# A change to a kernel

A Trainium2 kernel in raw Bass. Each change is traced through the code before it is run; then its result is given, and at the end why.

## The inputs

From the reference program:

~~~python
D_MODEL = 1024
BATCH = 1
SEQ = 512
DEPTH = 1
D_MIX = D_MODEL
GDN_HEADS = 4
GDN_DK = 128
GDN_DV = 128
GDN_QK = GDN_HEADS * GDN_DK
GDN_V = GDN_HEADS * GDN_DV
GDN_CONV = 4
GDN_CHUNK = 64
CF_CH = D_MIX - GDN_V
CF_KERNEL = 31
N_EXPERTS = 32
TOP_K = 4
D_FF = D_MODEL
SWIGLU_LIMIT = 7.0
SWIGLU_ALPHA = 1.702
MOE_BLOCK = 128
NORM_EPS = 1e-6
OFF_Q = 0
OFF_K = OFF_Q + GDN_QK
OFF_V = OFF_K + GDN_QK
OFF_Z = OFF_V + GDN_V
OFF_B = OFF_Z + GDN_V
OFF_A = OFF_B + GDN_HEADS
OFF_CF = OFF_A + GDN_HEADS
IN_COLS = OFF_CF + 2 * CF_CH
kernel_name = "hybrid_gdn_conformer_moe_block"
_drawn_inputs = setup_inputs
def setup_inputs(seed: int = 0) -> dict:
    key = jax.random.key(seed)
    ks = jax.random.split(key, 20)
    f32 = jnp.float32
    nrm = lambda k, shape, sc: jax.random.normal(k, shape, f32) * sc
    return {
        "x": jax.random.normal(ks[0], (BATCH, SEQ, D_MODEL), f32),
        "attn_norm_w": 1.0 + nrm(ks[1], (DEPTH, D_MODEL), 0.02),
        "w_in": nrm(ks[2], (DEPTH, D_MODEL, IN_COLS), D_MODEL ** -0.5),
        "gdn_conv_w": nrm(ks[3], (DEPTH, GDN_CONV, 2 * GDN_QK + GDN_V), GDN_CONV ** -0.5),
        "gdn_a_log": jnp.log(jax.random.uniform(ks[4], (DEPTH, GDN_HEADS), f32, 1.0, 16.0)),
        "gdn_dt_bias": nrm(ks[5], (DEPTH, GDN_HEADS), 0.1),
        "gdn_norm_w": 1.0 + nrm(ks[6], (DEPTH, GDN_DV), 0.02),
        "cf_dw_w": nrm(ks[7], (DEPTH, CF_KERNEL, CF_CH), CF_KERNEL ** -0.5),
        "cf_dw_b": nrm(ks[8], (DEPTH, CF_CH), 0.02),
        "cf_ln_w": 1.0 + nrm(ks[9], (DEPTH, CF_CH), 0.02),
        "cf_ln_b": nrm(ks[10], (DEPTH, CF_CH), 0.02),
        "w_out": nrm(ks[11], (DEPTH, D_MIX, D_MODEL), D_MIX ** -0.5),
        "ffn_norm_w": 1.0 + nrm(ks[12], (DEPTH, D_MODEL), 0.02),
        "w_router": nrm(ks[13], (DEPTH, D_MODEL, N_EXPERTS), D_MODEL ** -0.5),
        "b_router": nrm(ks[14], (DEPTH, N_EXPERTS), 0.01),
        "w_gate_up": nrm(ks[15], (DEPTH, N_EXPERTS, D_MODEL, 2 * D_FF), D_MODEL ** -0.5),
        "b_gate_up": nrm(ks[16], (DEPTH, N_EXPERTS, 2 * D_FF), 0.02),
        "w_down": nrm(ks[17], (DEPTH, N_EXPERTS, D_FF, D_MODEL), D_FF ** -0.5),
        "b_down": nrm(ks[18], (DEPTH, N_EXPERTS, D_MODEL), 0.02),
        "final_norm_w": 1.0 + nrm(ks[19], (D_MODEL,), 0.02),
    }
def setup_inputs(seed=0):
    import zlib
    import numpy as np
    out = dict(_drawn_inputs(seed))
    spreads = {}
    factors = {'gdn_dt_bias': 4.383, 'b_gate_up': 5.714, 'b_down': 6.606, 'final_norm_w': 2.831}
    for name, (base, spread) in spreads.items():
        noise = np.random.default_rng([zlib.crc32(name.encode()), seed]).standard_normal(out[name].shape)
        drawn = base * np.exp(spread * noise) if base else spread * noise
        out[name] = __import__('jax').numpy.asarray(drawn.astype(out[name].dtype))
    for name, factor in factors.items():
        out[name] = (out[name] * factor).astype(out[name].dtype)
    return out
~~~

## The kernel

This version passes the check below. Parts that the changes do not touch are left out, as marked.

~~~python
from contextlib import ExitStack
import concourse.bass as bass
from concourse import mybir
F32 = mybir.dt.float32
I32 = mybir.dt.int32
BF16 = mybir.dt.bfloat16
ALU = mybir.AluOpType
ACT = mybir.ActivationFunctionType
AX_X = mybir.AxisListType.X
P = 128
CHUNK = 64
TOP_K = 4
EPS = 1e-6
LIMIT = 7.0
ALPHA = 1.702
GROUP = 32
GROUPS = 4
CAP = GROUP * GROUPS
STAGES = 4
def block_kernel(nc, x, attn_norm_w, w_in, gdn_conv_w, gdn_a_log, gdn_dt_bias, gdn_norm_w, cf_dw_w, cf_dw_b,
                 cf_ln_w, cf_ln_b, w_out, ffn_norm_w, w_router, b_router, w_gate_up, b_gate_up, w_down,
                 b_down, final_norm_w, out):
    _, SEQ, D = x.shape
    H = gdn_a_log.shape[1]
    DK = gdn_norm_w.shape[1]
    QK = H * DK
    CF = cf_dw_w.shape[2]
    TAPS = cf_dw_w.shape[1]
    CONV = gdn_conv_w.shape[1]
    E = w_router.shape[2]
    T = SEQ // P
    KC = D // P
    CT = CF // P
    TH = T * H
    HALF = D // 2
    QD = D // 4
    PAD = TAPS - 1
    OFF_Z = 3 * QK
    OFF_BA = OFF_Z + QK
    OFF_CF = OFF_BA + 2 * H
    SLOT = 2 * D
    NR_ROWS = SEQ + P
    ROUNDS_MAX = -(-SEQ // CAP)
# ... lines 44 to 48 left out
    with ExitStack() as ctx:
        def sb(name, cols, dt=F32):
            return ctx.enter_context(nc.sbuf_tensor(name, [P, cols], dt))
        def sem(name):
            return ctx.enter_context(nc.semaphore(name))
        ring = sb("ring", 8 * SLOT)
        dslots = sb("dslots", 4 * SLOT)
# ... lines 56 to 76 left out
        def view(t, start, *dims):
            n = 1
            for d in dims:
                n *= d
            v = t[:, start:start + n]
            names = "abcd"[:len(dims)]
            if len(dims) > 1:
                v = v.rearrange(f"p ({' '.join(names)}) -> p {' '.join(names)}",
                                **{names[i]: dims[i] for i in range(1, len(dims))})
            return v
# ... lines 87 to 118 left out
        LEVELS = [1, 2, 4, 8, 16, 32]
# ... lines 120 to 130 left out
        def take(*dims):
            n = 1
            for d in dims:
                n *= d
            v = view(small, off[0], *dims)
            off[0] += n
            return v
        PT = take(CT, 52)
# ... lines 139 to 150 left out
        slot_gate = take(STAGES, GROUPS)
# ... lines 152 to 159 left out
        S = view(sqbuf, 0, H, P)
# ... lines 161 to 168 left out
        GT = vbuf[0:E, :]
# ... lines 170 to 178 left out
        actT = view(intra, CAP * 8, GROUPS, 2, P)
        yb = view(rows, 0, GROUPS, QD)
        finw = rows[:, D:2 * D]
        fin = view(hbuf, 0, T, D)
        bank = [ctx.enter_context(nc.psum_tensor(f"bank{i}", [P, 512], F32)) for i in range(8)]
        xn_dram = nc.dram_tensor("xn_rows", [NR_ROWS, D], F32, kind="Internal").ap()
        acc_dram = nc.dram_tensor("acc_rows", [NR_ROWS, D], F32, kind="Internal").ap()
# ... lines 186 to 189 left out
        slot_in = [sem(f"slot_in{i}") for i in range(12)]
# ... lines 191 to 213 left out
        uw_done, uw_ready = sem("uw_done"), sem("uw_ready")
        cacc_ready, mean_done, xc_ready, csq_ready, var_done, crs_ready, cy_ready, cth_ready, cmix_ready = (
            sem(n) for n in ("cacc_ready", "mean_done", "xc_ready", "csq_ready", "var_done", "crs_ready",
                             "cy_ready", "cth_ready", "cmix_ready"))
        ws_done, vn_ready, su_done, s_ready, o_done, o_copied = (sem(n) for n in (
            "ws_done", "vn_ready", "su_done", "s_ready", "o_done", "o_copied"))
        osq_ready, oss_ready, ors_ready, mix_ready, mix_turned, mixT_ready = (sem(n) for n in (
            "osq_ready", "oss_ready", "ors_ready", "mix_ready", "mix_turned", "mixT_ready"))
        op_done, x2_ready, rstd2_ready, xn_ready, xn_turned, xnT_ready = (sem(n) for n in (
            "op_done", "x2_ready", "rstd2_ready", "xn_ready", "xn_turned", "xnT_ready"))
        lgT_done, lgT_copied, lg_done, mx_ready, ex_ready, gate_ready = (sem(n) for n in (
            "lgT_done", "lgT_copied", "lg_done", "mx_ready", "ex_ready", "gate_ready"))
        pos_done, route_ready = sem("pos_done"), sem("route_ready")
        gt_done, gt_copied, bd_done, acc_ready = (sem(n) for n in ("gt_done", "gt_copied", "bd_done", "acc_ready"))
        hot_ready, idx_done, idx_ready, gathered, xt_done, xt_ready = (sem(n) for n in (
            "hot_ready", "idx_done", "idx_ready", "gathered", "xt_done", "xt_ready"))
        gu_used, hid_ready, ht_done, g2_ready, sg_ready, act_ready = (sem(n) for n in (
            "gu_used", "hid_ready", "ht_done", "g2_ready", "sg_ready", "act_ready"))
        d_used, y_ready, scattered = sem("d_used"), sem("y_ready"), sem("scattered")
        fss_ready, fin_ready, pool_step, landed = (sem(n) for n in ("fss_ready", "fin_ready", "pool_step",
                                                                    "landed"))
        half_read, router_ready, rows_known = sem("half_read"), sem("router_ready"), sem("rows_known")
        class Own:
            def __init__(self, eng, s):
                self.eng, self.s, self.n = eng, s, 0
            def mark(self, ins):
                ins.then_inc(self.s, 1)
                self.n += 1
            def settle(self):
                self.eng.wait_ge(self.s, self.n)
        TILES = [("cf", i // 2, i % 2) for i in range(2 * CT)]
        TILES += [("qkv", i // 3, i % 3) for i in range(3 * H)]
        TILES += [("z", t, 0) for t in range(T)]
        NT = len(TILES)
        Q0 = 2 * CT
        Z0 = Q0 + 3 * H
        CF_A, CF_B = OFF_CF, OFF_CF + CF
        UNITS = [CF_A, CF_B, CF_A + 256, CF_B + 256, 0, QK, 2 * QK, 256, QK + 256, 2 * QK + 256]
        UNIT_OF = {}
# ... lines 253 to 256 left out
        NU = len(UNITS) + 2
        LAST_TILE = {}
# ... lines 259 to 261 left out
        GDN_STEPS = 16
        XX_STEPS = 2 * len(LEVELS) - 1
        PER_SLOT = [5, 5, 6]
        def gdn_of(s):
            if s < Q0 + 4 or s >= Q0 + 4 + 3 * H:
                return None, []
            h, k = divmod(s - Q0 - 4, 3)
            a = sum(PER_SLOT[:k])
            return h, list(range(a, a + PER_SLOT[k]))
        def unit_ap(u):
            return view(ring, (u % 8) * SLOT, KC, 256) if u < NU - 2 else view(ring, (u % 8) * SLOT, 4, 512)
        def tokens_left(engine, i):
            return engine.value_load(left[0:1, bass.ds(i, 1)], min_val=0, max_val=SEQ)
        def visits_less_two(engine):
            return engine.value_load(n_iter[0:1, 0:1], min_val=E - 2, max_val=E * ROUNDS_MAX - 2)
        def bank_of(s):
            return bank[s % 3]
        PAIRS = [(bank[0], bank[1]), (bank[2], bank[7])]
        block = ctx.enter_context(nc.Block())
        @block.sync
        def _(sp):
# ... lines 283 to 290 left out
            for u in range(NU):
# ... lines 292 to 295 left out
                else:
                    c = 4 * (u - NU + 2)
                    src = win[:, c:c + 4, OFF_Z:OFF_Z + QK]
                sp.dma_start(unit_ap(u), src).then_inc(slot_in[u % 8], 16)
            for i in range(4):
                sp.wait_ge(proj_done, LAST_TILE[4 + i] + 1)
                sp.dma_start(view(ring, (4 + i) * SLOT, 2, D), wout[:, 2 * i:2 * i + 2, :]).then_inc(
                    slot_in[4 + i], 16)
            def gate_up(i, c):
                e = i % E
                sp.dma_start(view(ring, c * SLOT, SLOT), w_gate_up[0, e, c * P:(c + 1) * P, :]).then_inc(
                    slot_in[c], 16)
            def down(i, u):
                e = i % E
                sp.dma_start(view(dslots, u * SLOT, 2, D),
                             w_down[0, e, 2 * u * P:(2 * u + 2) * P, :].rearrange("(c p) n -> p c n", p=P)
                             ).then_inc(slot_in[8 + u], 16)
            sp.wait_ge(proj_done, NT)
            for t in range(T):
# ... lines 315 to 330 left out
            with sp.Fori(2, m + 2) as i:
# ... lines 332 to 334 left out
                for u in range(4):
                    sp.wait_ge(d_used, (i - 1) * 4 + u + 1)
                    down(i - 1, u)
            for u in range(4):
                sp.wait_ge(gu_used, m * KC + (KC + 2 * u + 2))
                sp.dma_start(view(ring, u * SLOT, 2, D),
                             w_down[0, E - 1, 2 * u * P:(2 * u + 2) * P, :].rearrange("(c p) n -> p c n", p=P)
                             ).then_inc(slot_in[u], 16)
            sp.wait_ge(scattered, m * (16 * GROUPS) + 32 * GROUPS)
            sp.wait_ge(acc_out, 16 * T)
            for t in range(T):
# ... lines 346 to 351 left out
        def _(pool):
            own = Own(pool, pool_self)
            def sel(v, pattern, base, ch, op=ALU.is_ge):
                own.mark(nc.gpsimd.affine_select(out=v, in_=v, compare_op=op, fill=0.0, base=base,
                                                 pattern=pattern, channel_multiplier=ch))
                own.settle()
# ... lines 358 to 408 left out
            def square(h, part):
                n = 2 * h + part
                pool.wait_ge(silu_ready, 3 * h + part + 1)
                if n >= 2:
                    pool.wait_ge(norm_ready, n - 1)
                src = (qT, kT)[part][h % 2]
                nc.gpsimd.tensor_tensor(sq[n % 2], src, src, ALU.mult).then_inc(sq_ready, 1)
            def mask_decays(h):
                bc = lambda m: m.rearrange("p (o c) -> p o c", o=1).to_broadcast([P, T, P])
                pool.wait_ge(dec_ready, 2 * h + 1)
                nc.gpsimd.tensor_tensor(Dm, Dm, bc(strict), ALU.mult).then_inc(dmask_ready, 1)
                pool.wait_ge(dec_ready, 2 * h + 2)
                nc.gpsimd.tensor_tensor(DT, DT, bc(triu), ALU.mult).then_inc(dmask_ready, 1)
# ... lines 422 to 444 left out
            def fetch_rows(now, stage, copies):
                nc.gpsimd.tensor_copy(now[:, :], idx[:, bass.ds(stage * GROUPS, GROUPS)]).then_inc(rows_known, 1)
                pool.wait_ge(rows_known, copies)
                pool.sem_inc(pool_step, 1)
            def gather(g):
                pool.indirect_dma_start(out=xg[:, g, :], out_offset=None, in_=xn_q,
                                        in_offset=bass.IndirectOffsetOnAxis(ap=idx_in[:, g:g + 1], axis=0),
                                        bounds_check=None).then_inc(gathered, 16)
            def scatter(g):
                pool.indirect_dma_start(out=acc_q,
                                        out_offset=bass.IndirectOffsetOnAxis(ap=idx_out[:, g:g + 1], axis=0),
                                        in_=yb[:, g, :], in_offset=None,
                                        compute_op=ALU.add).then_inc(scattered, 16)
            def idle(k, done):
                pool.dma_start(spare[0:1, k * H:(k + 1) * H], gdn_dt_bias[0:1, :]).then_inc(done, 16)
            def full_or_idle(i, full, empty):
                tokens = tokens_left(pool, i)
                with pool.If(tokens > 2 * GROUP):
                    full(2)
                    with pool.If(tokens > 3 * GROUP):
                        full(3)
                    with pool.Else():
                        empty(3)
                with pool.Else():
                    empty(2)
                    empty(3)
# ... lines 471 to 484 left out
            m = visits_less_two(pool)
            pool.sem_inc(landed, 1)
            pool.wait_ge(idx_ready, 3)
            pool.wait_ge(xt_done, 2)
            fetch_rows(idx_in, 2, 3)
            for g in range(GROUPS):
                gather(g)
            with pool.Fori(1, m + 2) as i:
                pool.wait_ge(idx_ready, i + 3)
                pool.wait_ge(xt_done, i + 2)
                pool.sem_inc(pool_step, 1)
                fetch_rows(idx_in, (i + 2) % STAGES, i * 2 + 2)
                for g in range(2):
                    gather(g)
                full_or_idle(i + 2, gather, lambda g: idle(g - 2, gathered))
                pool.wait_ge(y_ready, i + 1)
                pool.sem_inc(pool_step, 1)
                fetch_rows(idx_out, (i - 1) % STAGES, i * 2 + 3)
                for g in range(2):
                    scatter(g)
                full_or_idle(i - 1, scatter, lambda g: idle(g, scattered))
                pool.wait_ge(scattered, i * (16 * GROUPS))
                pool.sem_inc(landed, 1)
            pool.wait_ge(y_ready, m + 3)
            pool.sem_inc(pool_step, 1)
            fetch_rows(idx_out, (E - 1) % STAGES, m * 2 + 6)
            for g in range(GROUPS):
                scatter(g)
            pool.wait_ge(gathered, m * (16 * GROUPS) + 64 * GROUPS)
            pool.wait_ge(scattered, m * (16 * GROUPS) + 32 * GROUPS)
        @block.scalar
        def _(act):
            own = Own(act, act_self)
            A = nc.scalar.activation
            act.preload_act_table_set("natural_log_exp_and_others")
            act.dma_start(prow[0:TAPS, :], cf_dw_w[0]).then_inc(param_in, 16)
            act.dma_start(wab, win[:, :, OFF_BA:OFF_BA + 2 * H]).then_inc(gate_in, 16)
            act.dma_start(dtb, gdn_dt_bias[0:1, :].to_broadcast([P, H])).then_inc(gate_in, 16)
            act.dma_start(nA, gdn_a_log[0:1, :].to_broadcast([P, H])).then_inc(gate_in, 16)
            act.wait_ge(consts_ready, 1)
            for t in range(T):
                act.wait_ge(x_in[t], 16)
                own.mark(A(zrows[:, (t % 2) * D:(t % 2) * D + D], xr[:, t, :], ACT.Square,
                           accum_out=ssx[:, t:t + 1]))
                own.settle()
                own.mark(A(rstdx[:, t:t + 1], ssx[:, t:t + 1], ACT.Ln, bias=epst, scale=1.0 / D))
                own.settle()
                A(rstdx[:, t:t + 1], rstdx[:, t:t + 1], ACT.Exp, scale=-0.5).then_inc(rstdx_ready, 1)
            act.dma_start(bgu_rows, b_gate_up[0]).then_inc(bias_in, 16)
            act.dma_start(router, w_router[0].rearrange("(c p) e -> p c e", p=P)).then_inc(wr_in, 16)
# ... lines 535 to 537 left out
            for c in range(0, KC, 2):
                act.wait_ge(x_turned, c + 1)
                A(hT[:, c, :], bank[c][:, :], ACT.Copy, scale=PT[:, c % CT, 46 + c // CT:47 + c // CT]
                  ).then_inc(h_act, 1)
            act.wait_ge(ab_done, 1)
            A(ab_sb, bank[3][:, :], ACT.Copy).then_inc(ab_copied, 1)
            act.wait_ge(ab_turned, 1)
            act.wait_ge(gate_in, 48)
            act.wait_ge(ab_dve, 1)
            A(thb, view(bank[4], 0, T, 2 * H)[:, :, 0:H], ACT.Tanh, scale=0.5).then_inc(ab_act, 1)
            act.preload_act_table_set("natural_log_exp_and_others")
            own.mark(A(nA, nA, ACT.Exp))
# ... lines 550 to 557 left out
            def tile_copy(s):
                kind, a, b = TILES[s]
                if kind == "cf":
                    if b == 1:
# ... lines 562 to 564 left out
                        if a == 0:
                            act.wait_ge(ab_turned, 1)
                        A(th[a % 2], bank_of(s)[:, :], ACT.Tanh, scale=0.5).then_inc(proj_act, 1)
                elif kind == "qkv":
                    i = 3 * a + b
                    act.wait_ge(proj_done, s + 1)
                    if i >= 2:
                        act.wait_ge(conv_ready, i - 1)
                    A(preb[i % 2][:, CONV - 1:], bank_of(s)[:, :], ACT.Copy).then_inc(proj_act, 1)
                else:
                    act.wait_ge(proj_done, s + 1)
                    act.wait_ge(silu_ready, 3 * H)
                    if a >= 1:
                        act.wait_ge(proj_dve, CT + a)
                    A(th[1], bank_of(s)[:, :], ACT.Tanh, scale=0.5).then_inc(proj_act, 1)
            def tile_tanh(s):
                kind, a, b = TILES[s]
                if kind != "qkv":
                    return
                i = 3 * a + b
                act.wait_ge(conv_ready, i + 1)
                dst = (qT[a % 2], kT[a % 2], vT)[b]
                if i >= 1:
                    act.wait_ge(silu_ready, i)
                if i == 0:
                    act.wait_ge(proj_dve, CT)
                A(th[1], dst, ACT.Tanh, scale=0.5).then_inc(tanh_ready, 1)
            def tile_rs(s):
                kind, a, b = TILES[s]
                if kind != "qkv" or b == 2:
                    return
                n = 2 * a + b
                act.wait_ge(ssum_done, n + 1)
                v = sq[n % 2]
                own.mark(A(v, bank[3 + b][:, :], ACT.Ln, bias=epst, scale=0.25))
                own.settle()
                A(v, v, ACT.Exp, scale=-0.5).then_inc(rs_ready, 1)
            def gdn(h, k):
                if k == 0:
# ... lines 604 to 611 left out
                if k == GDN_STEPS - 1:
                    act.wait_ge(uw_done, h + 1)
                    A(uval[:, h, :, :], view(bank[3], 0, T, P), ACT.Copy).then_inc(uw_ready, 1)
                    w = view(bank[4], 0, T, 2, CHUNK)
                    d = wqT[:, h, :, :].rearrange("p (t f) c -> p t f c", f=2)
                    A(d[:, :, 0, 0:CHUNK], w[:, :, 0, :], ACT.Copy).then_inc(uw_ready, 1)
                    A(d[:, :, 1, CHUNK:P], w[:, :, 1, :], ACT.Copy).then_inc(uw_ready, 1)
            for s in range(NT + 1):
                h, steps = gdn_of(s)
# ... lines 621 to 629 left out
                if s == 5:
                    act.wait_ge(bias_turned, 1)
                    A(bgu.rearrange("p a b -> p (a b)"), bank[5][:, :], ACT.Copy).then_inc(bias_ready, 1)
            act.wait_ge(a_ready, H)
            act.dma_start(normrow, gdn_norm_w[0:1, :].to_broadcast([P, P])).then_inc(late_in, 16)
            act.preload_act_table_set("natural_log_exp_and_others")
            def conf_rstd():
                crs = vbuf[:, :]
                act.wait_ge(var_done, 1)
                act.wait_ge(kv_ready, H)
                own.mark(A(crs, bank[0][:, :], ACT.Ln, bias=epst, scale=1.0 / CF))
                own.settle()
                A(crs, crs, ACT.Exp, scale=-0.5).then_inc(crs_ready, 1)
            def o_copy(n):
                t, f = divmod(n, 2)
                ob, b = (CHUNK, 0) if f == 0 else (0, CHUNK)
                act.wait_ge(o_done, n + 1)
                if t >= 2:
                    act.wait_ge(mix_turned, t - 1)
                A(osb[t % 2][b:b + CHUNK, :, :], view(bank[3 + n % 2], 0, H, P)[ob:ob + CHUNK, :, :],
                  ACT.Copy).then_inc(o_copied, 1)
            def o_rstd(t):
                act.wait_ge(oss_ready, t + 1)
                if t >= 1:
                    act.wait_ge(mix_ready, t)
                own.mark(A(rsl, rso, ACT.Ln, bias=epst, scale=1.0 / DK))
                own.settle()
                A(rsl, rsl, ACT.Exp, scale=-0.5).then_inc(ors_ready, 1)
            def mixT_copy(t):
                act.wait_ge(mix_turned, t + 1)
                if t >= 2:
                    act.wait_ge(op_done, t - 1)
                A(mixT[t % 2], view(bank[6], 0, H, P), ACT.Copy).then_inc(mixT_ready, 1)
            def x2_rstd(t):
                act.wait_ge(x2_ready, t + 1)
                own.mark(A(zrows[:, 0:D], x2[:, t, :], ACT.Square, accum_out=ss2[:, t:t + 1]))
                own.settle()
                own.mark(A(rstd2[:, t:t + 1], ss2[:, t:t + 1], ACT.Ln, bias=epst, scale=1.0 / D))
                own.settle()
                A(rstd2[:, t:t + 1], rstd2[:, t:t + 1], ACT.Exp, scale=-0.5).then_inc(rstd2_ready, 1)
            def xnT_copy(t):
                act.wait_ge(xn_turned, t + 1)
                if t >= 2:
                    act.wait_ge(lgT_done, t - 1)
                A(xnT[t % 2][:, 0:4, :], view(bank[3], 0, 4, P), ACT.Copy)
                A(xnT[t % 2][:, 4:8, :], view(bank[4], 0, 4, P), ACT.Copy).then_inc(xnT_ready, 1)
            def lgT_copy(t):
                act.wait_ge(lgT_done, t + 1)
                if t >= 1:
                    act.wait_ge(lg_done, t)
                A(lgT, bank[5][:, 0:P], ACT.Copy).then_inc(lgT_copied, 1)
            def top_exp(t):
                act.wait_ge(mx_ready, t + 1)
                A(e4, e4, ACT.Exp, accum_out=sums[:, 0:1]).then_inc(ex_ready, 1)
# ... lines 684 to 719 left out
            act.wait_ge(gt_done, 1)
            A(GT, bank[7][0:E, :], ACT.Copy).then_inc(gt_copied, 1)
            def xT_copy(v):
                act.wait_ge(xt_done, v)
                A(xT[:, 0:2, :, :], view(bank[6], 0, 2, 2, P), ACT.Copy)
                A(xT[:, 2:4, :, :], view(bank[7], 0, 2, 2, P), ACT.Copy).then_inc(xt_ready, 1)
            xT_copy(1)
            act.wait_ge(route_ready, 1)
            m = visits_less_two(act)
            def hid_copy():
                for g in range(GROUPS):
                    A(hid[:, g, :], bank[g][:, :], ACT.Copy).then_inc(hid_ready, 1)
            def results(stage):
                gates = slot_gate.rearrange("p s g -> p (s g)")
                for g in range(GROUPS):
                    ins = A(yb[:, g, :], bank[4 + g // 2][:, (g % 2) * QD:(g % 2 + 1) * QD], ACT.Copy,
                            scale=gates[:, bass.ds(stage * GROUPS + g, 1)])
                ins.then_inc(y_ready, 1)
            def sigmoid_gate(visit):
                act.wait_ge(g2_ready, visit)
                A(sg, g2, ACT.Sigmoid, scale=ALPHA).then_inc(sg_ready, 1)
            act.sem_inc(y_ready, 1)
            act.wait_ge(gu_used, KC)
            hid_copy()
            xT_copy(2)
            sigmoid_gate(1)
            with act.Fori(1, m + 2) as i:
                act.wait_ge(gu_used, i * KC + KC)
                act.wait_ge(ht_done, i * 2)
                hid_copy()
                xT_copy(i + 2)
                sigmoid_gate(i + 1)
                act.wait_ge(d_used, i * 4 + 4)
                act.wait_ge(landed, i)
                results((i - 1) % STAGES)
            act.wait_ge(d_used, m * 4 + 12)
            act.wait_ge(landed, m + 2)
            results((E - 1) % STAGES)
            act.dma_start(finw, final_norm_w.rearrange("(o d) -> o d", o=1).to_broadcast([P, D])).then_inc(
                late_in, 16)
            act.preload_act_table_set("natural_log_exp_and_others")
            for t in range(T):
                act.wait_ge(fin_in[t], 16)
                A(zrows[:, (t % 2) * D:(t % 2 + 1) * D], fin[:, t, :], ACT.Square, accum_out=ssx[:, t:t + 1]
                  ).then_inc(fss_ready, 1)
                act.wait_ge(fss_ready, 3 * t + 1)
                A(ssx[:, t:t + 1], ssx[:, t:t + 1], ACT.Ln, bias=epst, scale=1.0 / D).then_inc(fss_ready, 1)
                act.wait_ge(fss_ready, 3 * t + 2)
                A(rstdx[:, t:t + 1], ssx[:, t:t + 1], ACT.Exp, scale=-0.5).then_inc(fss_ready, 1)
        @block.vector
        def _(dve):
            own = Own(dve, dve_self)
            V = nc.vector
            bcm = lambda m: m.rearrange("p (o c) -> p o c", o=1).to_broadcast([P, T, P])
            dve.wait_ge(consts_ready, 1)
            V.tensor_reduce(fold, ident.rearrange("p (j k) -> p k j", j=4)[:, 0:2 * H, :], AX_X, ALU.add
# ... lines 776 to 781 left out
            own.settle()
            dve.sem_inc(params_ready, 1)
            for t in range(T):
                dve.wait_ge(rstdx_ready, t + 1)
# ... lines 786 to 816 left out
            def cf_value(j):
                dve.wait_ge(proj_act, j + 1)
                V.scalar_tensor_tensor(out=ubuf[:, j, PAD:], in0=th[j % 2], scalar=1.0,
                                       in1=bank_of(2 * j)[:, :], op0=ALU.add, op1=ALU.mult
                                       ).then_inc(proj_dve, 1)
# ... lines 822 to 874 left out
            def norm(s):
                kind, h, b = TILES[s]
                if kind != "qkv" or b == 2:
                    return
                dst = (qT[h % 2], kT[h % 2])[b]
                dve.wait_ge(rs_ready, 2 * h + b + 1)
                V.scalar_tensor_tensor(out=dst, in0=dst, scalar=0.5 * (DK ** -0.5 if b == 0 else 1.0),
                                       in1=sq[b], op0=ALU.mult, op1=ALU.mult).then_inc(norm_ready, 1)
            def level(h, s):
                dve.wait_ge(p_done, 5 * h + LEVELS.index(s))
                V.tensor_tensor(Pm, view(bank[5], 0, T, P), bcm(lmask[s]), ALU.mult).then_inc(p_ready, 1)
            def level_x(h, s):
                k = LEVELS.index(s)
                dve.wait_ge(xx_done, 5 * h + k)
                V.tensor_tensor(XT, XT, view(bank[7], 0, T, P), ALU.subtract).then_inc(xx_ready, 1)
                if s < LEVELS[-1]:
                    dve.wait_ge(xx_ready, XX_STEPS * h + 2 * k + 1)
                    V.transpose(X[:, :, :], XT[:, :, :]).then_inc(xx_ready, 1)
# ... lines 893 to 977 left out
            def conf_center():
                dve.wait_ge(mean_done, 1)
                for j in range(CT):
                    V.scalar_tensor_tensor(out=cacc[:, j, :], in0=bank[1][:, :], scalar=-1.0 / CF,
                                           in1=cacc[:, j, :], op0=ALU.mult, op1=ALU.add).then_inc(xc_ready, 1)
            def router_scale():
                dve.wait_ge(wr_in, 48)
                for r in range(2):
                    ins = V.tensor_tensor(router[:, CT * r:CT * (r + 1), :], router[:, CT * r:CT * (r + 1), :],
                                          PT[:, :, 48 + r:49 + r].to_broadcast([P, CT, E]), ALU.mult)
                ins.then_inc(router_ready, 1)
            def conf_scale():
                dve.wait_ge(crs_ready, 1)
                for j in range(CT):
                    dve.wait_ge(csq_ready, j + 1)
                    V.tensor_tensor(cacc[:, j, :], cacc[:, j, :], vbuf[:, :], ALU.mult).then_inc(cy_ready, 1)
            def conf_silu():
                for j in range(CT):
                    dve.wait_ge(cth_ready, j + 1)
                    V.scalar_tensor_tensor(out=cacc[:, j, :], in0=ubuf[:, j, 0:SEQ], scalar=1.0,
                                           in1=cacc[:, j, :], op0=ALU.add, op1=ALU.mult).then_inc(cmix_ready, 1)
            def z_weight():
                dve.wait_ge(late_in, 16)
                dve.wait_ge(proj_dve, CT + T)
                for t in range(T):
                    zt = zr[:, t, :].rearrange("p (h c) -> p h c", h=H)
                    own.mark(V.scalar_tensor_tensor(
                        out=zt, in0=zt, scalar=0.5,
                        in1=normrow.rearrange("p (o c) -> p o c", o=1).to_broadcast([P, H, P]),
                        op0=ALU.mult, op1=ALU.mult))
# ... lines 1008 to 1024 left out
            def gated(t):
                dve.wait_ge(osq_ready, t + 1)
                V.tensor_reduce(rso, osq, AX_X, ALU.add).then_inc(oss_ready, 1)
                dve.wait_ge(ors_ready, t + 1)
                o = osb[t % 2]
                own.mark(V.tensor_tensor(o, o, rsl.rearrange("p (h o) -> p h o", o=1).to_broadcast([P, H, P]),
                                         ALU.mult))
                own.settle()
                V.tensor_tensor(o, o, zr[:, t, :].rearrange("p (h c) -> p h c", h=H), ALU.mult
                                ).then_inc(mix_ready, 1)
            def residual(t):
                pair = PAIRS[t % 2]
                dve.wait_ge(op_done, t + 1)
                dve.wait_ge(xres_in[t], 16)
                own.mark(V.tensor_tensor(x2[:, t, 0:HALF], pair[0][:, :], x2[:, t, 0:HALF], ALU.add))
                own.mark(V.tensor_tensor(x2[:, t, HALF:D], pair[1][:, :], x2[:, t, HALF:D], ALU.add))
                own.settle()
                dve.sem_inc(x2_ready, 1)
            def normed(t):
                dve.wait_ge(rstd2_ready, t + 1)
                if t >= 2:
                    dve.wait_ge(xn_out[t % 2], 16 * (t // 2))
                if t == 0:
                    dve.wait_ge(zero_out, 32)
                    dve.wait_ge(wr_in, 48)
                V.scalar_tensor_tensor(out=xn[:, t % 2, :], in0=x2[:, t, :], scalar=rstd2[:, t:t + 1],
                                       in1=ffnw[:, :], op0=ALU.mult, op1=ALU.mult).then_inc(xn_ready, 1)
# ... lines 1052 to 1135 left out
            def hot(e):
                for t in range(T):
                    V.tensor_scalar(ohv[:, t, :], slot_no[:, :], pos[:, t, bass.ds(e, 1)], None,
                                    ALU.is_equal).then_inc(hot_ready, 1)
            def lower(e):
                V.tensor_scalar(pos[:, :, bass.ds(e, 1)], pos[:, :, bass.ds(e, 1)], float(-CAP), None,
                                ALU.add).then_inc(hot_ready, 1)
            gates = slot_gate.rearrange("p s g -> p (s g)")
            STEPS_IDX = 7
# ... lines 1145 to 1148 left out
                def mk(ins):
                    nonlocal c
                    ins.then_inc(s, 1)
                    c = c + 1
# ... lines 1153 to 1207 left out
            def act_part(e, visit, base):
# ... lines 1209 to 1211 left out
                def bias(half):
                    v = bgu[:, half * KC:(half + 1) * KC, bass.ds(e, 1)]
                    return v.rearrange("p (j hh) o -> p hh j (o)", hh=2).to_broadcast([P, 2, 4, GROUP])
                def four(v):
                    return v.rearrange("p hh (j s) -> p hh j s", j=4)
# ... lines 1217 to 1234 left out
                dve.wait_ge(s, c)
                dve.wait_ge(d_used, visit * 4)
                flat = lambda v: v.rearrange("p g hh n -> p (g hh n)")
                V.scalar_tensor_tensor(out=flat(actT), in0=flat(u2), scalar=1.0, in1=flat(g2), op0=ALU.add,
                                       op1=ALU.mult).then_inc(act_ready, 1)
            STEPS_ACT = 2 * GROUPS + 2
            LOOP_OWN = STEPS_IDX + STEPS_ACT
# ... lines 1242 to 1259 left out
        def _(pe):
            M = nc.tensor.matmul
            TR = nc.tensor.transpose
# ... lines 1263 to 1284 left out
            def bias_turn():
                pe.wait_ge(bias_in, 16)
                for j in range(2 * KC):
                    ins = TR(view(bank[5], 0, 2 * KC, E)[:, j, :], bgu_rows[:, j * P:(j + 1) * P], ident[0:E, 0:E])
                ins.then_inc(bias_turned, 1)
# ... lines 1290 to 1306 left out
            def free_bank(s):
                p = s - 3
                if p < 0:
                    return
                kind, a, b = TILES[p]
                if kind == "cf":
                    pe.wait_ge(proj_dve, a + 1)
                elif kind == "qkv":
                    pe.wait_ge(proj_act, CT + 3 * a + b + 1)
                else:
                    pe.wait_ge(proj_dve, CT + a + 1)
            def proj(s, c):
# ... lines 1319 to 1321 left out
                if kind == "z":
                    u = NU - 2 + c // 4
                    pe.wait_ge(slot_in[u % 8], 32)
                    ins = M(bank_of(s)[:, :], hT[:, c, a * P:(a + 1) * P], unit_ap(u)[:, c % 4, :],
                            start=(c == 0), stop=(c == KC - 1))
                else:
                    u, half = UNIT_OF[s]
                    pe.wait_ge(slot_in[u % 8], 16 * (u // 8 + 1))
                    ins = M(bank_of(s)[:, :], unit_ap(u)[:, c, half * P:(half + 1) * P], hT[:, c, :],
                            start=(c == 0), stop=(c == KC - 1))
                if c == KC - 1:
                    ins.then_inc(proj_done, 1)
            def ssum(i):
                h, b = divmod(i, 3)
                if b == 2:
                    return
                pe.wait_ge(sq_ready, 2 * h + b + 1)
                if h >= 1:
                    pe.wait_ge(kv_ready, h)
                elif b == 1:
                    pe.wait_ge(ga_ready, 1)
                if h >= 2:
                    pe.wait_ge(uw_ready, 3 * (h - 1))
                M(bank[3 + b][:, :], ones, sq[b], start=True, stop=True).then_inc(ssum_done, 1)
            def gdn(h, k):
                q, kk = qT[h % 2], kT[h % 2]
# ... lines 1348 to 1381 left out
                if 5 <= k < 15:
                    lv = 1 + (k - 5) // 2
                    if k % 2 == 1:
                        pe.wait_ge(xx_ready, XX_STEPS * h + (2 if lv == 1 else 2 * lv - 1))
                        for t in range(T):
                            ins = M(bank[5][:, t * P:(t + 1) * P], Am[:, t, :], XT[:, t, :], start=True, stop=True)
# ... lines 1388 to 1404 left out
            AT = {0: (1, 3, 5, 7, 8), 5: (2, 4, 5, 7, 8), 10: (1, 2, 4, 5, 7, 8)}
# ... lines 1406 to 1422 left out
            def conf_mean():
                pe.wait_ge(cacc_ready, CT)
                pe.wait_ge(proj_dve, CT + T)
                for j in range(CT):
                    ins = M(bank[1][:, :], ones, cacc[:, j, :], start=(j == 0), stop=(j == CT - 1))
                ins.then_inc(mean_done, 1)
            def conf_var():
                pe.wait_ge(csq_ready, CT)
                for j in range(CT):
                    ins = M(bank[0][:, :], ones, ubuf[:, j, 0:SEQ], start=(j == 0), stop=(j == CT - 1))
                ins.then_inc(var_done, 1)
            def ws(n):
                pe.wait_ge(s_ready, H * n)
                if n >= 2:
                    pe.wait_ge(o_copied, n - 1)
                for h in range(H):
                    ins = M(bank[3 + n % 2][:, h * P:(h + 1) * P], wqT[:, h, n, :], S[:, h, :],
                            start=(h == 0), stop=False, skip_group_check=True)
                ins.then_inc(ws_done, 1)
# ... lines 1442 to 1461 left out
            def mix_turn(t):
                pe.wait_ge(mix_ready, t + 1)
                if t >= 1:
                    pe.wait_ge(mixT_ready, t)
                for h in range(H):
                    ins = TR(bank[6][:, h * P:(h + 1) * P], osb[t % 2][:, h, :], ident)
                ins.then_inc(mix_turned, 1)
            def outp(t, k0, k1):
                pair = PAIRS[t % 2]
                for k in range(k0, k1):
# ... lines 1472 to 1475 left out
                    if k == 0 and t == 0:
                        pe.wait_ge(cmix_ready, CT)
                        pe.wait_ge(crs_ready, 1)
                        for i in range(4):
                            pe.wait_ge(slot_in[4 + i], 32)
                    if c == 0 and half == 0:
                        pe.wait_ge(mixT_ready, t + 1)
# ... lines 1483 to 1487 left out
            def xn_turn(t):
                pe.wait_ge(x2_ready, t + 1)
                if t >= 1:
                    pe.wait_ge(xnT_ready, t)
                else:
                    pe.wait_ge(o_copied, 2 * T)
                for c in range(KC):
                    ins = TR(bank[3 + c // 4][:, (c % 4) * P:(c % 4 + 1) * P], x2[:, t, c * P:(c + 1) * P],
                             ident)
                ins.then_inc(xn_turned, 1)
# ... lines 1498 to 1510 left out
            def logits_turn(t):
                pe.wait_ge(lgT_copied, t + 1)
                if t == 0:
                    pe.wait_ge(mixT_ready, T)
                else:
                    pe.wait_ge(mx_ready, t)
                TR(bank[6][:, 0:P], lgT, ident).then_inc(lg_done, 1)
# ... lines 1518 to 1571 left out
            def idx_mm(e, hot_wait):
                pe.wait_ge(hot_ready, hot_wait)
                for g in range(GROUPS):
                    for t in range(T):
                        ins = M(bank[6][:, 6 * g:6 * g + 6], ohv[:, t, g, :],
                                tgv[:, t, bass.ds(e, 1), :].rearrange("p o c -> p (o c)"),
                                start=(t == 0), stop=(t == T - 1))
                ins.then_inc(idx_done, 1)
            def xt_turn(g_wait):
                pe.wait_ge(gathered, g_wait)
                for g in range(GROUPS):
                    for hh in range(2):
                        b = bank[6 + g // 2]
                        c = (g % 2) * 256 + hh * P
                        ins = TR(b[:, c:c + P], xg[:, g, hh * P:(hh + 1) * P], ident)
                ins.then_inc(xt_done, 1)
# ... lines 1588 to 1597 left out
            def routed_bias(t):
                if t == 0:
                    pe.wait_ge(bias_in, 32)
                else:
                    pe.wait_ge(acc_ready, t)
                for half in range(2):
                    ins = M(bank[4 + half][:, :], GT[:, t * P:(t + 1) * P], bdn[:, half * HALF:(half + 1) * HALF],
                            start=True, stop=True)
                ins.then_inc(bd_done, 1)
            def gu_mm(c, g):
                w = view(ring, c * SLOT, 2, D)
                for j in range(4):
                    ins = M(bank[g][GROUP * j:GROUP * (j + 1), :],
                            xT[:, g, c % 2, (c // 2) * GROUP:(c // 2 + 1) * GROUP],
                            w[:, :, j * QD:(j + 1) * QD], start=(c == 0), stop=(c == KC - 1))
                return ins
            def gate_up(i, first=False):
                tokens = tokens_left(pe, i)
                for c0 in range(0, KC, 2):
                    pe.wait_ge(slot_in[c0], i * 16 + 48)
                    pe.wait_ge(slot_in[c0 + 1], i * 16 + 48)
                    with pe.If(tokens > 2 * GROUP):
                        for c in (c0, c0 + 1):
                            gu_mm(c, 2)
                        with pe.If(tokens > 3 * GROUP):
                            for c in (c0, c0 + 1):
                                gu_mm(c, 3)
                    for c in (c0, c0 + 1):
                        for g in range(2):
                            ins = gu_mm(c, g)
                        ins.then_inc(gu_used, 1)
                    if first and c0 == 0:
                        idx_mm(1, 2 * T + 1)
                        routed_bias(0)
                    if first and c0 == 2:
                        routed_bias(1)
                        routed_bias(2)
                    if first and c0 == 4:
                        routed_bias(3)
                    if first and c0 == 6:
                        pe.wait_ge(idx_ready, 2)
                        idx_mm(2, 3 * T + 2)
                    if not first and c0 == 4:
                        pe.wait_ge(half_read, i * 2)
                        idx_mm((i + 2) % E, (i + 3) * (T + 1) - 1)
            def down_mm(u, g, last):
                w = view(ring if last else dslots, u * SLOT, 2, D)
                for cc in range(2):
                    c = 2 * u + cc
                    for j in range(4):
                        b, col = bank[4 + g // 2], (g % 2) * QD
                        ins = M(b[GROUP * j:GROUP * (j + 1), col:col + QD],
                                actT[:, g, c % 2, (c // 2) * GROUP:(c // 2 + 1) * GROUP],
                                w[:, cc, j * QD:(j + 1) * QD],
                                start=(c == 0 and g % 2 == 0), stop=(c == KC - 1),
                                skip_group_check=True)
                return ins
            def down(i, tokens, units, last=False):
                for u in units:
                    if last:
                        pe.wait_ge(slot_in[u], i * 16 + 64)
                    else:
                        pe.wait_ge(slot_in[8 + u], i * 16 + 16)
                    with pe.If(tokens > 2 * GROUP):
                        down_mm(u, 2, last)
                        with pe.If(tokens > 3 * GROUP):
                            down_mm(u, 3, last)
                    down_mm(u, 0, last)
                    down_mm(u, 1, last).then_inc(d_used, 1)
            def hid_turn(i, half):
                if half == 0:
                    pe.wait_ge(hid_ready, (i + 1) * GROUPS)
                for g in range(GROUPS):
                    for hh in range(2):
                        c = (g % 2) * 256 + hh * P
                        ins = TR(bank[6 + g // 2][:, c:c + P],
                                 hid[:, g, half * QD + hh * P:half * QD + (hh + 1) * P], ident)
                ins.then_inc(ht_done, 1)
            pe.wait_ge(xt_ready, 1)
            gate_up(0, first=True)
            pe.wait_ge(idx_ready, 3)
            xt_turn(32 * GROUPS)
            pe.wait_ge(xt_ready, 2)
            hid_turn(0, 0)
            pe.wait_ge(half_read, 1)
            hid_turn(0, 1)
            with pe.Fori(1, m + 2) as i:
                pe.wait_ge(hid_ready, i * GROUPS)
                gate_up(i)
                pe.wait_ge(idx_ready, i + 3)
                xt_turn(i * (16 * GROUPS) + 32 * GROUPS)
                pe.wait_ge(act_ready, i)
                pe.wait_ge(y_ready, i)
                tokens = tokens_left(pe, i - 1)
                down(i - 1, tokens, (0, 1))
                pe.wait_ge(xt_ready, i + 2)
                hid_turn(i, 0)
                down(i - 1, tokens, (2, 3))
                pe.wait_ge(half_read, i * 2 + 1)
                hid_turn(i, 1)
            pe.wait_ge(act_ready, m + 2)
            pe.wait_ge(y_ready, m + 2)
            down(m + 1, tokens_left(pe, m + 1), range(4), last=True)
_INS = ['x', 'attn_norm_w', 'w_in', 'gdn_conv_w', 'gdn_a_log', 'gdn_dt_bias', 'gdn_norm_w', 'cf_dw_w', 'cf_dw_b',
        'cf_ln_w', 'cf_ln_b', 'w_out', 'ffn_norm_w', 'w_router', 'b_router', 'w_gate_up', 'b_gate_up', 'w_down',
        'b_down', 'final_norm_w']
def kernel(**inputs):
    import numpy as _np
    import concourse.bacc as _bacc
    from concourse import mybir as _mybir
    from concourse.bass_utils import run_bass_kernel_spmd as _run
    nc = _bacc.Bacc("TRN2", target_bir_lowering=False, num_devices=1)
    arrays, args = {}, []
    for name in _INS:
        a = _np.ascontiguousarray(inputs[name])
        arrays[f"in_{name}_dram"] = a
        args.append(nc.dram_tensor(f"in_{name}_dram", a.shape, _mybir.dt.from_np(a.dtype), kind="ExternalInput").ap())
    shape = tuple(inputs['x'].shape)
    args.append(nc.dram_tensor("out_0_dram", shape, _mybir.dt.float32, kind="ExternalOutput").ap())
    block_kernel(nc, *args)
    r = _run(nc, [arrays], core_ids=[0])
    return r.results[0]["out_0_dram"]
~~~

## The check

Each version is built for the chip and then run in the instruction-level simulator with its race detector on. The run must end, and the outputs must be finite and agree with the reference within bounds. A version can fail by a data race, a semaphore race, a deadlock, NaN or inf, wrong values, a read of memory that it has not written, or a refusal by the build. The simulator fills memory that was never written with NaN and refuses most reads of bytes that still belong to an earlier tile. The race detector takes semaphore waits and drains, with what follows from them, as order. Queue order serves between TensorE's matmuls and transposes, except in the row-tile case below; on another engine it does not order a compute instruction's write after an earlier compute instruction's read, whatever the distance. It also counts as data races, when nothing orders them, two engines on one PSUM bank and 32-partition quadrant, reads included; two matmuls from different row tiles of one tiling mode into one bank and quadrant; and two Pool instructions in which different Q7 cores both read or both write the same 16 partitions, the cores being counted from each operand's start partition. A wait on an engine's compute instruction covers its earlier compute instructions. Most reads of SBUF or PSUM bytes last written under another tensor's name are refused, padding included.

## Change 1, to the kernel above

~~~diff
--- before.py
+++ after.py
@@ -229,7 +229,7 @@
             "hot_ready", "idx_done", "idx_ready", "gathered", "xt_done", "xt_ready"))
         gu_used, hid_ready, ht_done, g2_ready, sg_ready, act_ready = (sem(n) for n in (
             "gu_used", "hid_ready", "ht_done", "g2_ready", "sg_ready", "act_ready"))
-        d_used, y_ready, scattered = sem("d_used"), sem("y_ready"), sem("scattered")
+        d_used, y_ready, scattered, y_last = sem("d_used"), sem("y_ready"), sem("scattered"), sem("y_last")
         fss_ready, fin_ready, pool_step, landed = (sem(n) for n in ("fss_ready", "fin_ready", "pool_step",
                                                                     "landed"))
         half_read, router_ready, rows_known = sem("half_read"), sem("router_ready"), sem("rows_known")
@@ -505,10 +505,10 @@
                 full_or_idle(i - 1, scatter, lambda g: idle(g, scattered))
                 pool.wait_ge(scattered, i * (16 * GROUPS))
                 pool.sem_inc(landed, 1)
-            pool.wait_ge(y_ready, m + 3)
-            pool.sem_inc(pool_step, 1)
             fetch_rows(idx_out, (E - 1) % STAGES, m * 2 + 6)
             for g in range(GROUPS):
+                pool.wait_ge(y_last, g + 1)
+                pool.sem_inc(pool_step, 1)
                 scatter(g)
             pool.wait_ge(gathered, m * (16 * GROUPS) + 64 * GROUPS)
             pool.wait_ge(scattered, m * (16 * GROUPS) + 32 * GROUPS)
@@ -752,9 +752,11 @@
                 act.wait_ge(d_used, i * 4 + 4)
                 act.wait_ge(landed, i)
                 results((i - 1) % STAGES)
-            act.wait_ge(d_used, m * 4 + 12)
             act.wait_ge(landed, m + 2)
-            results((E - 1) % STAGES)
+            for g in range(GROUPS):
+                act.wait_ge(d_used, m * 4 + (9 + g))
+                A(yb[:, g, :], bank[4 + g // 2][:, (g % 2) * QD:(g % 2 + 1) * QD], ACT.Copy,
+                  scale=slot_gate[:, (E - 1) % STAGES, g:g + 1]).then_inc(y_last, 1)
             act.dma_start(finw, final_norm_w.rearrange("(o d) -> o d", o=1).to_broadcast([P, D])).then_inc(
                 late_in, 16)
             act.preload_act_table_set("natural_log_exp_and_others")
@@ -1652,18 +1654,15 @@
                                 start=(c == 0 and g % 2 == 0), stop=(c == KC - 1),
                                 skip_group_check=True)
                 return ins
-            def down(i, tokens, units, last=False):
+            def down(i, tokens, units):
                 for u in units:
-                    if last:
-                        pe.wait_ge(slot_in[u], i * 16 + 64)
-                    else:
-                        pe.wait_ge(slot_in[8 + u], i * 16 + 16)
+                    pe.wait_ge(slot_in[8 + u], i * 16 + 16)
                     with pe.If(tokens > 2 * GROUP):
-                        down_mm(u, 2, last)
+                        down_mm(u, 2, False)
                         with pe.If(tokens > 3 * GROUP):
-                            down_mm(u, 3, last)
-                    down_mm(u, 0, last)
-                    down_mm(u, 1, last).then_inc(d_used, 1)
+                            down_mm(u, 3, False)
+                    down_mm(u, 0, False)
+                    down_mm(u, 1, False).then_inc(d_used, 1)
             def hid_turn(i, half):
                 if half == 0:
                     pe.wait_ge(hid_ready, (i + 1) * GROUPS)
@@ -1697,7 +1696,23 @@
                 hid_turn(i, 1)
             pe.wait_ge(act_ready, m + 2)
             pe.wait_ge(y_ready, m + 2)
-            down(m + 1, tokens_left(pe, m + 1), range(4), last=True)
+            tokens = tokens_left(pe, m + 1)
+            for u in range(4):
+                pe.wait_ge(slot_in[u], m * 16 + 80)
+            def last_down(g):
+                for u in range(4):
+                    ins = down_mm(u, g, True)
+                ins.then_inc(d_used, 1)
+            last_down(0)
+            last_down(1)
+            with pe.If(tokens > 2 * GROUP):
+                last_down(2)
+                with pe.If(tokens > 3 * GROUP):
+                    last_down(3)
+                with pe.Else():
+                    pe.sem_inc(d_used, 1)
+            with pe.Else():
+                pe.sem_inc(d_used, 2)
 _INS = ['x', 'attn_norm_w', 'w_in', 'gdn_conv_w', 'gdn_a_log', 'gdn_dt_bias', 'gdn_norm_w', 'cf_dw_w', 'cf_dw_b',
         'cf_ln_w', 'cf_ln_b', 'w_out', 'ffn_norm_w', 'w_router', 'b_router', 'w_gate_up', 'b_gate_up', 'w_down',
         'b_down', 'final_norm_w']
~~~

### Trace

1. The diff in order:
   - Semaphores: `y_last` is added.
   - Pool tail: the `y_ready >= m+3` wait goes. `fetch_rows` into `idx_out` moves ahead of any result wait, and each `scatter(g)` waits `y_last >= g+1` and bumps `pool_step`.
   - ScalarE tail: `d_used >= 4m+12` plus `results` becomes four copies. Copy g waits `d_used >= 4m+9+g`, reads `bank[4+g//2]`, writes `yb[:, g, :]` and increments `y_last`.
   - `down` loses `last`, so it keeps only `dslots` and `slot_in[8+u]`.
   - TensorE tail: four waits on `slot_in[u]` come up front, then `last_down(g)` for g = 0, 1, 2, 3, with `pe.sem_inc(d_used, ...)` in the Else arms.

2. Weight waits. The old last visit waited `i*16+64` with i = m+1, which is 16m+80. The new one waits `m*16+80`, the same count on `slot_in[0..3]`. All four slots are awaited before the first `down_mm(u, g, True)`, which reads `ring`. SyncE fills them after `gu_used` and needs nothing from the new tail, so no cycle appears here.

3. Do the `d_used` counts agree? The loop runs `down(i-1, ...)` for i = 1..m+1, giving 4(m+1) = 4m+4. The loop's own ScalarE wait for visit i-1 is `i*4+4`, against 4i from these calls. The constants therefore include four earlier increments, made in lines left out. SyncE's `(i-1)*4+u+1` for refilling unit u after visit i-2 shows the same offset. Before the tail the value is 4m+8. `last_down(0)` raises it to 4m+9, `last_down(1)` to 4m+10, and groups 2 and 3 or their Else increments to 4m+12. The final total equals the old one, so no wait starves.

4. Accumulation flags in the new order. The start flag is `c == 0 and g % 2 == 0`. `last_down(0)` at c = 0 clears bank 4's bits on quadrants j = 0..3 and then accumulates c = 1..7 in columns 0:256. `last_down(1)` never starts. Its columns 256:512 still have clear bits at c = 0, so they are overwritten, then added to. The Trainium skill's PSUM page describes this idiom: `first_mm` only on the first group, with disjoint columns. Bank 5 works the same way with groups 2 and 3. The sums are right.

5. Operand legality. `slot_gate` is `[P, STAGES, GROUPS]`, so `slot_gate[:, (E-1)%STAGES, g:g+1]` is a `[P,1]` scale. This is the same element as `gates[:, stage*4+g]`. The output `yb[:, g, :]` is 256 fp32 in SBUF. Legal.

6. Pool side. After loop trip m+1 the wait `scattered >= (m+1)*64` covers every earlier scatter that read `idx_out`, so rewriting it early is safe. Trip i ends with `rows_known` at 2i+3, which is 2m+5 at the last trip. The tail expects 2m+6, which agrees. The `idx` stage for E-1 was prepared under an `idx_ready` wait inside the loop. Each scatter reads `yb[:, g, :]` after `y_last >= g+1`, incremented by the copy that wrote it. Copies overwrite `yb` only after `landed >= m+2` (one initial increment plus m+1 trips). That is ordered.

7. `y_ready` now ends at 1 + (m+1) = m+2. TensorE waits for exactly m+2 and Pool no longer waits for m+3. No deadlock appears. `pool_step` gains three increments; no printed wait reads it.

8. What does TensorE do while copy 0 runs? Copy 0 starts at `d_used >= 4m+9`, that is, when `last_down(0)` has completed. It reads `bank[4][:, 0:256]` on all 128 partitions. TensorE goes straight from `last_down(0)` to `last_down(1)` with no wait between. The latter issues 4 units × 2 × 4 = 32 matmuls into `bank[4 + 1//2]`, again bank 4, columns 256:512, quadrants 0 to 3. Are disjoint columns enough? No. The PSUM page says two engines on one bank and quadrant collide whatever the columns, and the check counts that as a data race. No edge runs from copy 0 to `last_down(1)`: TensorE waits on nothing that ScalarE raises after `y_ready` m+2. The copy's wait excludes only `last_down(0)`.

9. Does anything else close it? The old code waited for all four units before reading any of bank 4 or 5, and the loop still does so through `i*4+4`. In the loop, the next write of these banks is behind `y_ready >= i`. The tail has neither guard between groups 0 and 1. With more than 96 tokens the same happens in bank 5: copy 2 waits 4m+11 while `last_down(3)` writes. The bank 4 pair does not depend on the token count, because `last_down(0)` and `last_down(1)` sit outside the `If`.

10. The Else increments. `pe.sem_inc(d_used, 2)` follows `last_down(1)` with no wait on its completion. The PSUM page says a sequencer-only increment can fire once earlier matmuls are dispatched, before they complete. With at most 64 tokens, `d_used` could go from 4m+8 to 4m+10 while `last_down(0)` is still running, so the wait for 4m+9 could be met by the wrong increment. With 65 to 96 tokens the single increment has the same weakness. This is a possible semaphore race, but it depends on the last visit's token count and on how the increment is carried out.

11. Skipped groups: copies 2 and 3 still read bank 5 when its matmuls are skipped, as `results` did, and Pool scatters by `idx_out` regardless. The rows for empty slots depend on lines left out. Which data those copies meet is not changed by the reordering.

12. Weighing. Counts, flags, weight waits and Pool's waits hold. Two faults remain. The semaphore race of step 10 hangs on data, the last visit's token count. The collision of step 8 is present on every schedule and token count: ScalarE reads bank 4 for group 0 while TensorE may write bank 4 for group 1, with nothing ordering them. The forecast is a data race on PSUM bank 4, with the semaphore race on `d_used` as the second candidate.

Verdict before the run: it fails with a data race (chance of passing: 3 in 100).

### Result

The version failed with a data race.

~~~text
PsumBankConflict: PSUM bank conflict (core 0): Activation READ(bank4) and the earlier PE WRITE(bank4) both use PSUM bank 4, partitions 0-31, and nothing orders them: the earlier instruction is PE instruction #7295 and engine Activation is only synchronized with PE instructions through #7286.
Prior Instruction I-4542 :  PE Matmult out=[dt.float32@bank4_set+256:[[512, 32], [1, 256]]] in=[dt.float32@ring_set+2048:[[16384, 128], [1, 256]], dt.float32@intra_set+1312:[[2048, 128], [1, 32]]] start_tensor_calc=False stop_tensor_calc=False tile_size=(128, 32) tile_position=(0, 0) 
Current Instruction I-1145 : ACT Activation wait:S[d_used]>=R[Activation_tmp_1142] out=[dt.float32@rows_set:[[4096, 128], [1, 256]]] in=[dt.float32@bank4_set:[[512, 128], [1, 256]], 0, dt.float32@small_set+1262:[[2048, 128], [1, 1]], 0] func=ActivationFunctionType.Copy  update:S[y_last]++1
~~~

## Trying a fix

Step 8 found it: the ACT read of `bank4` into `rows_set` is copy 0, PE #7295 is a `last_down(1)` matmul at column 256, and #7286 is as far as ACT's wait reaches. Copies must wait per bank. The patch also orders step 10's increments.

~~~diff
--- before.py
+++ after.py
@@ -755,5 +755,5 @@
             act.wait_ge(landed, m + 2)
             for g in range(GROUPS):
-                act.wait_ge(d_used, m * 4 + (9 + g))
+                act.wait_ge(d_used, m * 4 + (10 + g // 2 * 2))
                 A(yb[:, g, :], bank[4 + g // 2][:, (g % 2) * QD:(g % 2 + 1) * QD], ACT.Copy,
                   scale=slot_gate[:, (E - 1) % STAGES, g:g + 1]).then_inc(y_last, 1)
@@ -1706,4 +1706,5 @@
             last_down(0)
             last_down(1)
+            pe.wait_ge(d_used, m * 4 + 10)
             with pe.If(tokens > 2 * GROUP):
                 last_down(2)
~~~

Copies 0 and 1 now start after both bank 4 groups, copies 2 and 3 at 4m+12, after all bank 5 work. TensorE's own wait orders every later increment after those counted in 4m+10; 4m+12 counts them all, so the inner Else needs no wait. Before the tail `d_used` stands at 4m+8, so nothing starves. The remaining risk is that offset, which rests on left-out lines, or a fault hidden in the Pool tail. Chance of passing: 88 in 100.

The patched version passed the check.

The run confirms that the two edits together pass; the patched version was not run on a chip. It cures the fault, giving up the overlap of copy 0 with group 1 and of copy 2 with group 3. "Copies must wait per bank" is too strong: a TensorE wait on `y_last` between a bank's two groups would also order them. The added TensorE wait was not tested alone. The 4m+8 offset rests on left-out lines, as the forecast says.

## Why change 1 failed

The deciding rule stands in the check and on the Trainium skill's PSUM page: two engines may not use one bank and quadrant unordered, even at disjoint columns. Before the change, ScalarE waited for `m * 4 + 12` before any read of the last visit's results, and TensorE wrote nothing afterwards.

A chip would be harmed: by that page, overlap raises `PSUM_COLLISION` and readers mostly get wrong data.

The trace in hindsight. The forecast was right, and by the reported cause. Step 8 decided it, and step 9 correctly added that the bank 4 pair does not depend on the token count. The counts of steps 3, 6 and 7 hold: `d_used` 4m+8 before the tail, `y_ready` m+2, `rows_known` 2m+6.

The four earlier `d_used` increments in step 3 rest on left-out lines, though the printed constants agree with them.

Step 10's semaphore race was not reported, and no run shows whether it would be. In the patched version TensorE waits for 4m+10 before any Else increment, so these are ordered after the increments that copies 0 and 1 count, and 4m+12 counts them all. Step 11's reads of skipped groups remain there, still from bank 5.

To carry over. When one final wait is split so that results are copied out group by group, check that the next group's matmuls do not write the PSUM bank and quadrant being read, unless a wait orders the two; disjoint columns do not separate the engines.
